# A change to a kernel

A Trainium2 kernel in Tile. Each change is traced through the code before it is run; then its result is given, and at the end why.

## The inputs

From the reference program:

~~~python
D_MODEL = 1024
BATCH = 1
SEQ = 256
DEPTH = 2
DEC_BATCH = 8
DEC_SEQ = 16
PAST_LEN = 256
CHUNK = 64
HEAD_DIM = 64
N_MIXERS = 2
A_HEADS = 16
A_LEFT_CHUNKS = 8
A_REL_CLIP = 128
B_Q_HEADS = 16
B_KV_HEADS = 4
B_WINDOW = 128
B_LEFT_CHUNKS = B_WINDOW // CHUNK
D_FF = 2816
ROPE_THETA = 10000.0
LN_EPS = 1e-5
DEEPNORM_ALPHA = (2.0 * DEPTH) ** 0.25
DEEPNORM_BETA = (8.0 * DEPTH) ** -0.25
N_A_LAYERS = (DEPTH + 1) // 2
N_B_LAYERS = DEPTH // 2
kernel_name = "streaming_chunkband_sinkswa_macaron_step"
_drawn_inputs = setup_inputs
def setup_inputs(seed: int = 0) -> dict:
    key = jax.random.key(seed)
    ks = jax.random.split(key, 16)
    f32 = jnp.float32
    def nrm(k, shape, scale):
        return scale * jax.random.normal(k, shape, f32)
    la = min(A_LEFT_CHUNKS * CHUNK, PAST_LEN)
    lb = min(B_WINDOW, PAST_LEN)
    qkv_b_cols = (B_Q_HEADS + 2 * B_KV_HEADS) * HEAD_DIM
    return {
        "x_prompt": nrm(ks[0], (BATCH, SEQ, D_MODEL), 1.0),
        "x_sample": nrm(ks[1], (DEC_BATCH, DEC_SEQ, D_MODEL), 1.0),
        "cache_a_k": nrm(ks[2], (N_A_LAYERS, DEC_BATCH, la, A_HEADS, HEAD_DIM), 1.0),
        "cache_a_v": nrm(ks[3], (N_A_LAYERS, DEC_BATCH, la, A_HEADS, HEAD_DIM), 1.0),
        "cache_b_k": nrm(ks[4], (N_B_LAYERS, DEC_BATCH, lb, B_KV_HEADS, HEAD_DIM), 1.0),
        "cache_b_v": nrm(ks[5], (N_B_LAYERS, DEC_BATCH, lb, B_KV_HEADS, HEAD_DIM), 1.0),
        "ln_g": 1.0 + nrm(ks[6], (DEPTH, 3, D_MODEL), 0.02),
        "ln_b": nrm(ks[7], (DEPTH, 3, D_MODEL), 0.02),
        "w_ffn_in": nrm(ks[8], (DEPTH, 2, D_MODEL, 2 * D_FF), D_MODEL ** -0.5),
        "w_ffn_down": nrm(ks[9], (DEPTH, 2, D_FF, D_MODEL), DEEPNORM_BETA * D_FF ** -0.5),
        "w_qkv_a": nrm(ks[10], (N_A_LAYERS, D_MODEL, 3 * A_HEADS * HEAD_DIM), D_MODEL ** -0.5),
        "w_o_a": nrm(ks[11], (N_A_LAYERS, A_HEADS * HEAD_DIM, D_MODEL),
                     DEEPNORM_BETA * (A_HEADS * HEAD_DIM) ** -0.5),
        "rel_bias_a": nrm(ks[12], (N_A_LAYERS, A_HEADS, 2 * A_REL_CLIP + 1), 0.5),
        "w_qkv_b": nrm(ks[13], (N_B_LAYERS, D_MODEL, qkv_b_cols), D_MODEL ** -0.5),
        "w_o_b": nrm(ks[14], (N_B_LAYERS, B_Q_HEADS * HEAD_DIM, D_MODEL),
                     DEEPNORM_BETA * (B_Q_HEADS * HEAD_DIM) ** -0.5),
        "sinks_b": nrm(ks[15], (N_B_LAYERS, B_Q_HEADS), 1.0),
    }
def setup_inputs(seed=0):
    import zlib
    import numpy as np
    out = dict(_drawn_inputs(seed))
    spreads = {}
    factors = {'sinks_b': 8.0}
    for name, (base, spread) in spreads.items():
        noise = np.random.default_rng([zlib.crc32(name.encode()), seed]).standard_normal(out[name].shape)
        drawn = base * np.exp(spread * noise) if base else spread * noise
        out[name] = __import__('jax').numpy.asarray(drawn.astype(out[name].dtype))
    for name, factor in factors.items():
        out[name] = (out[name] * factor).astype(out[name].dtype)
    return out
~~~

## The kernel

This version passes the check below. Parts that the changes do not touch are left out, as marked.

~~~python
import math
from contextlib import ExitStack
import numpy as np
import concourse.bass as bass
import concourse.tile as tile
from concourse import mybir
from concourse.masks import make_identity
from concourse._compat import with_exitstack
F32 = mybir.dt.float32
F32R = mybir.dt.float32r
AF = mybir.ActivationFunctionType
ALU = mybir.AluOpType
AX = mybir.AxisListType
PSUM = bass.MemoryType.PSUM
P = 128
D = 1024
KC = D // P
T = 384
NT = T // P
SEQ = 256
DB, DS = 8, 16
PAST = 256
HD = 64
# ... lines 24 to 30 stand in the diff
WINB = 128
ALPHA = 4.0 ** 0.25
EPS = 1e-5
SCALE = HD ** -0.5
NEG = -3.0e38
WARM = 2
@with_exitstack
def encoder_step(ctx, tc, a, o):
    nc = tc.nc
    const = ctx.enter_context(tc.tile_pool(name="const", bufs=1))
    xp = ctx.enter_context(tc.tile_pool(name="xp", bufs=1))
    gp = ctx.enter_context(tc.tile_pool(name="gp", bufs=1))
    stp = ctx.enter_context(tc.tile_pool(name="stp", bufs=4))
    wr = ctx.enter_context(tc.tile_pool(name="wr", bufs=3))
    ps = ctx.enter_context(tc.tile_pool(name="ps", bufs=8, space=PSUM))
    ident = const.tile([P, P], F32, name="ident")
    make_identity(nc, ident)
    mhalf = const.tile([P, 1], F32, name="mhalf")
    nc.gpsimd.memset(mhalf, -0.5)
# ... lines 50 to 70 stand in the diff
                    w = slice(c.start * P, c.stop * P)
                    nc.sync.dma_start(raw[:, w], a["w_first"][k, :, w])
                split(xTf[:, k].rearrange("p (t q) -> p t q", q=P), xh[:, :, k], xl[:, :, k])
# ... lines 74 to 104 stand in the diff
        nc.gpsimd.dma_start(gb[:, 1, :], a["ln_b"][layer, n].partition_broadcast(P))
        return gb
    def to_xT(t):
        for h in range(2):
            pt = bank()
            for j in range(4):
                nc.tensor.transpose(
                    out=pt[:, j * P:(j + 1) * P],
                    in_=x[:, t, (4 * h + j) * P:(4 * h + j + 1) * P],
                    identity=ident,
                )
            split(
                pt.rearrange("p (j q) -> p j q", q=P),
# ... lines 118 to 123 stand in the diff
        for h in range(2):
            sl = slice(h * 512, (h + 1) * 512)
            nc.vector.scalar_tensor_tensor(
                z[:, sl], z[:, sl], alpha, acc[h], op0=ALU.mult, op1=ALU.add
            )
            nc.vector.bn_stats(st[:, h, :], z[:, sl])
        mv = stp.tile([P, 2], F32, name="mv")
        nc.vector.bn_aggr(mv, st.rearrange("p a b -> p (a b)"))
        ve = stp.tile([P, 1], F32, name="ve")
        nc.vector.tensor_scalar(ve, mv[:, 1:2], eps, None, op0=ALU.add)
        rstd = stp.tile([P, 1], F32, name="rstd")
        nc.gpsimd.tensor_tensor(rstd, ve, mhalf, op=ALU.pow)
        for h in range(2):
            sl = slice(h * 512, (h + 1) * 512)
            nc.vector.scalar_tensor_tensor(
                z[:, sl], z[:, sl], mv[:, 0:1], gb[:, 0, sl], op0=ALU.subtract, op1=ALU.mult
            )
            if final and t < NT - 1 and h:
                nc.scalar.mul(z[:, sl], z[:, sl], rstd)
                nc.gpsimd.tensor_tensor(z[:, sl], z[:, sl], gb[:, 1, sl], op=ALU.add)
            else:
                nc.vector.scalar_tensor_tensor(
                    z[:, sl], z[:, sl], rstd, gb[:, 1, sl], op0=ALU.mult, op1=ALU.add
                )
            if final:
                nc.sync.dma_start(o["y"][t, :, sl], z[:, sl])
        if not final:
            pending.append(t)
    pending = []
# ... lines 153 to 172 stand in the diff
            def gated(hf, gate, up, name):
                sg = tp.tile(list(hf.shape), F32, name=name)
                nc.scalar.activation(sg, gate, AF.Silu)
                nc.vector.tensor_tensor(hf, sg, up, op=ALU.mult)
            def in_chunk(j):
# ... lines 178 to 200 stand in the diff
                    q = slice(t * P, (t + 1) * P)
                    pt = bank()
                    for j in range(2):
                        nc.tensor.transpose(out=pt[:, j * P:(j + 1) * P], in_=hf[:, j, :], identity=ident)
                    with tc.high_priority(offset=30):
                        for j in range(2):
                            split(pt[:, j * P:(j + 1) * P], hs[j][0][:, q], hs[j][1][:, q])
                last = None
                for t in range(NT):
                    flush(t)
                    pk = bank()
                    pv = pk.rearrange("p (s f) -> p s f", s=4)
# ... lines 213 to 223 stand in the diff
                    if last:
                        turn(*last)
                    last = t, hf
                for wn in ws:
                    W.done(wn)
                yield
                turn(*last)
# ... lines 231 to 250 stand in the diff
                    W.done(wn)
                for j in range(2):
                    hf = tp.tile([P, T], F32, name="hf")
                    gated(hf, pks[2 * j], pks[2 * j + 1], "sg")
                    hs[j] = hp.tile([P, T], F32R, name="hh"), hp.tile([P, T], F32R, name="hl")
                    split(hf, hs[j][0], hs[j][1])
            if first:
                opening()
                with tc.issue_after(hold(hs[1])):
                    gb = load_gb(layer, n)
# ... lines 261 to 281 stand in the diff
                    if h == 1:
                        flush(t - 1)
                    for j in range(NF - NTAIL, NF):
                        down(j, ws[j], t, h)
                        if t == NT - 1 and h == 1:
# ... lines 287 to 292 stand in the diff
        )
    class Flow:
        def __init__(self, room, width):
            self.room, self.width, self.clock = room, width, 0.0
            self.waiting, self.active, self.done = [], [], set()
        def add(self, needs, takes, unit):
            self.waiting.append((needs, takes, unit))
        def fits(self, takes):
            return all(
                sum(e[2].get(r, 0) for e in self.active) + n <= self.room[r] for r, n in takes.items()
            )
        def step(self, e):
            said = next(e[1], None)
            if said is None:
# ... lines 307 to 312 left out
        def pump(self):
            moved = False
            for e in list(self.active):
                if e[0] <= self.clock and e[4] <= self.done and self.fits(e[3]):
                    self.step(e)
                    moved = True
            for w in list(self.waiting):
                if len(self.active) >= self.width:
                    break
                if w[0] <= self.done and self.fits(w[1]):
                    self.waiting.remove(w)
                    e = [0.0, w[2], {}, {}, set()]
                    self.active.append(e)
                    self.step(e)
# ... lines 327 to 331 left out
        def until(self, *what):
            while not set(what) <= self.done:
                if not self.pump():
                    able = [
                        e for e in self.active
                        if e[4] <= self.done and self.fits({r: n for r, n in e[3].items() if r != "bank"})
# ... lines 338 to 340 left out
                    self.step(e)
    class Mixer:
        def __init__(self, kind, stack):
            self.kind = kind
            self.mp = stack.enter_context(tc.tile_pool(name=f"mp{kind}", bufs=1))
            self.m1 = stack.enter_context(tc.tile_pool(name=f"mo{kind}", bufs=1))
            self.m2 = stack.enter_context(tc.tile_pool(name=f"mq{kind}", bufs=2))
            self.m3 = stack.enter_context(tc.tile_pool(name=f"mr{kind}", bufs=3))
            self.m4 = stack.enter_context(tc.tile_pool(name=f"ms{kind}", bufs=4))
            self.oTp = self.mp.tile([P, KC, SEQ], F32, name=f"oTp{kind}")
            self.whole = set(range(KC))
            self.oTs = self.mp.tile([P, KC, P], F32, name=f"oTs{kind}")
            room = {"bank": 6, "kt": 2, "vc": 3, "s": 4, "bt": 4, "pT": 3, "ob": 2}
            if kind == "b":
                room = {"bank": 6, "sp": 3, "s": 3, "pTp": 2, "pT": 2, "qr": 2}
            self.flow = Flow(room, 6 if kind == "a" else 7)
            self.x_read = False
        def prompt_unit(self, c, qT, kT, v_of, heads, mask_of):
            masks = [mask_of(h) for h in heads]
            yield 0, 2.1, {"bt": 2}, {"bank": 2, "s": 2}
            pks = [bank(), bank()]
            for r in range(2):
                w = slice(64 * r, 64 * r + 64)
                nc.tensor.matmul(pks[r][:, 0:256], qT[w, 128:256], kT[w, 0:256], start=True, stop=True)
            for r in range(2):
                w = slice(64 * r, 64 * r + 64)
                nc.tensor.matmul(pks[r][:, 256:384], qT[w, 0:128], kT[w, 0:128], start=True, stop=True)
            ss = []
            for r in range(2):
                h = heads[r]
                s = self.m4.tile([P, T], F32, name="s")
                nm = stp.tile([P, 2], F32, name="nm")
                scores(s[:, 0:256], pks[r][:, 0:256], masks[r], nm[:, 0:1])
                scores(s[:, 256:384], pks[r][:, 256:384], masks[r][:, 128:256], nm[:, 1:2])
                sm = stp.tile([P, 2], F32, name="sm")
                for i, w in enumerate((slice(0, 256), slice(256, 384))):
# ... lines 377 to 381 left out
                for i, w in enumerate((slice(0, 256), slice(256, 384))):
                    nc.vector.tensor_scalar(s[:, w], s[:, w], rc[:, i:i + 1], None, op0=ALU.mult)
                ss.append(s)
            self.flow.done.add(("sc", c))
            yield 0.65, 2.45, {"bank": 2, "s": 2}, {"bank": 2, "pT": 2}
            pTs = []
            for r in range(2):
                pt = bank()
                for i, j in enumerate((2, 0, 1)):
                    nc.tensor.transpose(
                        out=pt[:, i * P:(i + 1) * P], in_=ss[r][:, j * P:(j + 1) * P], identity=ident
                    )
                pT = self.m3.tile([P, T], F32, name="pT")
                nc.scalar.copy(pT[:, :T], pt[:, :T])
                pTs.append(pT)
            yield 0.65, 0.455, {"bank": 2, "pT": 2}, {"bank": 1}
            po = bank()
            for r in range(2):
                w = slice(64 * r, 64 * r + 64)
                nc.tensor.matmul(po[w, 0:256], v_of(0, heads[r]), pTs[r][:, 0:256], start=True, stop=False)
            for r in range(2):
                w = slice(64 * r, 64 * r + 64)
# ... lines 404 to 407 left out
        def put_prompt(self, c, po):
            self.flow.clock += 0.65
            if self.x_read:
                self.split_prompt(c, po)
            else:
                nc.scalar.copy(self.oTp[:, c], po)
            self.flow.done.add(("p", c))
        def split_prompt(self, c, o):
            self.whole.discard(c)
            split(o.rearrange("p (t q) -> p t q", q=P), xh[:, 0:2, c], xl[:, 0:2, c])
# ... lines 418 to 427 stand in the diff
            for t, ks in [(t, ks) for ks in halves for t in range(2)] + [(2, ks) for ks in halves]:
                if t == 2:
                    self.flow.until(*samples[ks[0] // 4::2])
                    w = slice(ks[0], ks[0] + 4)
                    split(self.oTs[:, w], xh[:, 2, w], xl[:, 2, w])
                if ks[0] == 0:
                    accs[t] = [bank(), bank()]
                for k in ks:
                    if t == 0:
# ... lines 437 to 439 left out
                        ws[k] = W.take()
                    project(k, ws[k], t)
                    if t == 2:
                        W.done(ws[k])
                    self.flow.slot(1.3)
                if ks[0]:
                    with tc.high_priority(offset=5):
                        layer_norm(t, accs[t], ALPHA, EPS, gb, False)
                else:
# ... lines 449 to 462 stand in the diff
                for t in range(NT):
                    if first:
                        flush(t)
                    for i in range(KC // per):
                        if first and 2 * i == KC // per:
                            flush(t + 1)
                        products(i, t)
                        if whole and t == NT - 1:
                            W.done(ws[i])
                    each(t, acc[t])
                if not whole:
                    for wn in ws:
                        W.done(wn)
                return
            for i in range(KC // per):
                ws.append(W.take())
                for t in range(NT):
                    products(i, t)
                W.done(ws[i])
            for t in range(NT):
                each(t, acc[t])
    def mixer_a():
        with ExitStack() as st:
# ... lines 486 to 488 left out
            v = m.mp.tile([P, NT, D], F32, name="va")
# ... lines 490 to 494 left out
            def v_half(g):
                c = slice(512 * g, 512 * g + 512)
                def keep(t, acc):
                    nc.scalar.copy(v[:, t, c], acc)
                    nc.scalar.dma_start(o["av"][t, :, c], v[:, t, c])
                m.natural(512, keep, first=g == 0)
                flow.done.add(("v", g))
            def mask_of(h):
                bt = m.m4.tile([P, SEQ], F32, name="bt")
                nc.sync.dma_start(bt, a["bias_p"][h])
                return bt
            def qk(c):
                if c >= 2:
# ... lines 508 to 520 stand in the diff
                            flow.slot(1.95)
                    W.done(wn)
                    if s == 0:
                        qT = m.m2.tile([P, SEQ], F32, name="qTa")
                        nc.scalar.mul(qT, pk[:, 0:SEQ], SCALE)
                        pv = pk[:, SEQ:T].rearrange("p (b q) -> p b q", q=DS)
                        nc.scalar.mul(qbd[0:64, c, :, 0:DS], pv[0:64], SCALE)
                        nc.scalar.mul(qbd[64:P, c, :, DS:2 * DS], pv[64:P], SCALE)
                    else:
                        kT = m.m2.tile([P, T], F32, name="kTa")
                        nc.scalar.copy(kT, pk[:, :T])
                        nc.scalar.dma_start(o["akT"][c], kT)
                        nc.scalar.copy(kTs[:, c, :], pk[:, SEQ:T])
                        flow.done.add(("qk", c))
                        units[c] = qT, kT
            units = {}
            def prompt(c):
                qT, kT = units[c]
# ... lines 539 to 541 left out
            def sample(b, g):
# ... lines 543 to 552 left out
                pk = bank()
                for j in range(4):
                    nc.tensor.matmul(
                        pk[32 * j:32 * j + 32, 0:n], qbd[:, 4 * g + j, b, :], kt[:, j, :], start=True, stop=True
                    )
                s = m.m4.tile([P, T], F32, name="s")
                nm = stp.tile([P, 1], F32, name="nms")
                scores(s[:, :n], pk[:, :n], bs[:, g, :], nm)
# ... lines 561 to 565 left out
                pt = bank()
                for i in range(2):
                    nc.tensor.transpose(out=pt[:, i * P:(i + 1) * P], in_=s[:, i * P:(i + 1) * P], identity=ident)
                nc.tensor.transpose(out=pt[0:DS, PAST:PAST + P], in_=s[:, PAST:n], identity=ident)
                pT = m.m3.tile([P, T], F32, name="pT")
                nc.scalar.copy(pT[:, :PAST], pt[:, :PAST])
                nc.scalar.copy(pT[0:DS, PAST:PAST + P], pt[0:DS, PAST:PAST + P])
                yield 0.35, 1.78, {"vc": 1, "bank": 1, "pT": 1}, {"bank": 1, "ob": 1}
                po = bank()
                for i in range(3):
                    for j in range(4):
                        w = slice(i * P + 32 * j, i * P + 32 * j + 32)
                        d = slice(j * P, (j + 1) * P)
# ... lines 579 to 589 left out
                pv = pq[:, :P].rearrange("p (j r q) -> p j r q", j=4, r=2)
                w = slice(b * DS, b * DS + DS)
                for r in range(2):
                    e = slice(64 * r, 64 * r + 64)
                    nc.scalar.copy(m.oTs[e, 4 * g:4 * g + 4, w], pv[e, :, r, :])
                flow.done.add(("s", b, g))
            def add_p(c):
                flow.add({("qk", c), ("v", c // 4)}, {"bt": 2}, prompt(c))
            def add_s(b, g):
                flow.add({("qk", max(4 * g - 1, 0))}, {"kt": 1}, sample(b, g))
# ... lines 600 to 629 left out
    def mixer_b(sunk):
        with ExitStack() as st:
# ... lines 632 to 663 left out
            def keys(t, acc):
# ... lines 665 to 667 left out
                pt = bank()
# ... lines 669 to 684 left out
            def queries(t, c, acc):
# ... lines 686 to 690 left out
                pt = bank()[:, 0:HD * nh]
# ... lines 692 to 706 left out
            def prompt(c):
                g = c // 4
                pks = [bank(), bank()]
# ... lines 710 to 738 left out
                for h, js in enumerate(((0, 1, 2, 4), (3, 5))):
                    pt = bank()
                    for i, j in enumerate(js):
                        nc.tensor.transpose(
                            out=pt[:, i * P:(i + 1) * P], in_=sp[:, j * P:(j + 1) * P], identity=ident
                        )
                    nc.scalar.copy(
                        pT[:, 4 * h:4 * h + len(js)].rearrange("p j r q -> p (j r q)"), pt[:, 0:len(js) * P]
# ... lines 747 to 749 left out
                for t, js in enumerate((slice(0, 4), slice(4, 6))):
                    for r in range(2):
                        w = slice(64 * r, 64 * r + 64)
# ... lines 753 to 763 left out
            def sample(b, g):
                pk = bank()[:, 0:2 * n].rearrange("p (i k) -> p i k", i=2)
                for i in range(2):
                    for r in range(2):
                        w = slice(64 * r, 64 * r + 64)
                        nc.tensor.matmul(
                            pk[w, i, :], qs[w, g, b + i].rearrange("p j q -> p (j q)"), kc[w, b + i, g, :],
# ... lines 771 to 773 left out
                nc.vector.tensor_reduce(nm, pk, axis=AX.X, op=ALU.max, negate=True)
# ... lines 775 to 777 left out
                for i in range(2):
                    nc.scalar.activation(
                        s[:, i], pk[:, i], AF.Exp, bias=nm[:, i:i + 1], accum_out=sm[:, i:i + 1]
# ... lines 781 to 783 left out
                nc.vector.tensor_tensor(sm, sm, es, op=ALU.add)
                rc = stp.tile([P, 2], F32, name="rc")
                nc.vector.reciprocal(rc, sm)
                for i in range(2):
                    nc.vector.tensor_scalar(s[:, i], s[:, i], rc[:, i:i + 1], None, op0=ALU.mult)
                yield 0.5, 3.5, {"bank": 1, "s": 1}, {"bank": 1, "pT": 1}
                pt = bank()
                for i in range(2):
                    nc.tensor.transpose(out=pt[:, i * P:(i + 1) * P], in_=s[:, i, 0:P], identity=ident)
                for i in range(2):
                    nc.tensor.transpose(
                        out=pt[0:DS, (2 + i) * P:(3 + i) * P], in_=s[:, i, P:n], identity=ident
                    )
                pT = m.m2.tile([P, 512], F32, name="pT")
                nc.scalar.copy(pT[:, 0:2 * P], pt[:, 0:2 * P])
                nc.vector.tensor_copy(pT[0:DS, 2 * P:], pt[0:DS, 2 * P:])
                yield 0.45, 0.7, {"bank": 1, "pT": 1}, {"bank": 1}
                po = bank()[:, 0:P].rearrange("p (i m) -> p i m", i=2)
                for i in range(2):
                    for l in range(2):
                        for r in range(2):
                            w = slice(64 * r, 64 * r + 64)
                            u = slice((2 * l + i) * P + 64 * r, (2 * l + i) * P + 64 * r + 64)
                            d = slice(P * g + 64 * r, P * g + 64 * r + 64)
# ... lines 808 to 811 left out
                for i in range(2):
                    w = slice((b + i) * DS, (b + i) * DS + DS)
                    nc.scalar.copy(m.oTs[:, 4 * g:4 * g + 4, w], po[:, i, :].rearrange("p (j q) -> p j q", q=DS))
                flow.done.add(("s", b, g))
            def add_p(c):
                flow.add({("k", 0), ("k", 1), ("q", 0, c), ("q", 1, c)}, {"bank": 2, "sp": 1}, prompt(c))
            def add_s(b, g):
                flow.add({("k", 2)} | {("q", 2, 4 * g + j) for j in range(4)}, {"bank": 1, "s": 1}, sample(b, g))
            def take_q(t, acc):
                flow.add(set(), {"qr": 1}, queries(t, 0, acc))
            def take_kv(t, acc):
                flow.add(set(), {"qr": 1}, keys(t, acc[:, 0:KVB * HD]))
                nc.scalar.copy(v[:, t, :], acc[:, KVB * HD:])
                if t >= 1:
                    nc.scalar.dma_start(o["bv"][t - 1], v[:, t, :])
            def take_q2(t, acc):
                flow.waiting.insert(t, (set(), {"qr": 1}, queries(t, 4, acc)))
            m.natural(512, take_q, first=True)
# ... lines 830 to 840 left out
            m.finish(gb, [("s", b, g) for b in range(0, DB, 2) for g in range(2)])
    order = ffn_order(0, 0)
    w = a["w_qk_a"]
    for g in range(2):
        order += [a["w_v_a"][g, i] for i in range(KC // 2)]
        order += [w[s, c] for c in range(4 * g, 4 * g + 4) for s in range(2)]
    order += [a["w_o_a"][k] for k in range(KC)]
    order += ffn_order(0, 1) + ffn_order(1, 0)
    order += [a["w_qkv_b"][c, i] for c in range(3) for i in range(KC // 2)]
# ... lines 850 to 865 stand in the diff
        mixer_a()
    ffn(0, 1, 2)
    ffn(1, 0, 0)
    mixer_b(sunk)
    ffn(1, 1, 2, final=True)
def _layout(i):
    c = np.ascontiguousarray
    f = {k: np.asarray(v) for k, v in i.items()}
    x = np.concatenate([f["x_prompt"].reshape(SEQ, D), f["x_sample"].reshape(DB * DS, D)])
    w_in = f["w_ffn_in"].reshape(2, 2, KC, P, 2, NF, P)
# ... lines 876 to 885 left out
    pair = np.array([8 * g + 4 * r + j for g in range(2) for j in range(4) for r in range(2)])
    wqb = np.concatenate([wqb[:, :D].reshape(D, HB, HD)[:, pair].reshape(D, D), wqb[:, D:]], axis=1)
    wqkv = np.concatenate([wqb[:, :512], wqb[:, D:], wqb[:, 512:D]], axis=1)
    wob = f["w_o_b"][0].reshape(HB, HD, D)[pair]
    half = HD // 2
    pos = np.concatenate([np.arange(SEQ), PAST + np.arange(DB * DS) % DS]).astype(np.float32)
    inv = np.float32(10000.0) ** (-np.arange(half, dtype=np.float32) / np.float32(half))
# ... lines 893 to 895 left out
    return {
        "x": c(x.reshape(NT, P, D)),
        "xT": c(x.T.reshape(KC, P, T).transpose(1, 0, 2)),
        "w_in": c(w_in.transpose(0, 1, 5, 4, 3, 2, 6).reshape(2, 2, NF, 2, P, KC * P)),
        "w_first": c(
            w_in[0, 0, :, :, :, 0:2].transpose(0, 1, 3, 2, 4).reshape(KC, P, 4 * P)
        ),
        "w_down": c(f["w_ffn_down"].reshape(2, 2, NF, P, D)),
# ... lines 904 to 917 left out
        "rope": c(rope.reshape(2, NT, P, HD).transpose(2, 0, 1, 3).astype(np.float32)),
    }
_OUTS = {
    "y": (NT, P, D),
    "akT": (8, P, T),
    "av": (NT, P, D),
# ... lines 924 to 926 left out
def kernel(**inputs):
# ... lines 928 to 930 left out
    data = _layout(inputs)
# ... lines 932 to 940 left out
    y = y.reshape(T, D)
    ak = akT.reshape(D, T).T
    av = av.reshape(T, D)
# ... lines 944 to 955 left out
~~~

## The check

Each version is built for the chip and then run in the instruction-level simulator with its race detector on. The run must end, and the outputs must be finite and agree with the reference within bounds. A version can fail by a data race, a semaphore race, a deadlock, NaN or inf, wrong values, a read of memory that it has not written, or a refusal by the build. The simulator fills memory that was never written with NaN and refuses most reads of bytes that still belong to an earlier tile. Tile gives a tile its slot at its first write; tiles of one tag take their slots in the order in which the code first writes them, while other ready work may be reordered; a deadlock over slots is found when the kernel is built.

## Change 1, to the kernel above

~~~diff
--- before.py
+++ after.py
@@ -24,7 +24,10 @@
 FF = 2816
 NF = FF // P
 NTAIL = 4
-RING = 8
+RING = 16
+UNIT = 512
+PLAIN = 4
+HQ = 64
 HA = 16
 HB, KVB = 16, 4
 CLIP = 128
@@ -50,21 +53,57 @@
     x = xp.tile([P, NT, D], F32, name="x")
     xh = xp.tile([P, NT, KC, P], F32R, name="xh")
     xl = xp.tile([P, NT, KC, P], F32R, name="xl")
-    ring_h = xp.tile([P, RING, 1024], F32R, name="ring_h")
-    ring_l = xp.tile([P, RING, 1024], F32R, name="ring_l")
+    ring_h = xp.tile([P, RING, UNIT], F32R, name="ring_h")
+    ring_l = xp.tile([P, RING, UNIT], F32R, name="ring_l")
     def bank():
         return ps.tile([P, 512], F32, name="bank")
     def split(src, hi, lo):
         nc.scalar.copy(hi, src)
         nc.vector.tensor_tensor(lo, src, hi.bitcast(F32), op=ALU.subtract)
+    class Chunk:
+        names = ("A11", "A12", "S2", "S1", "S3", "A22", "S4")
+        def __init__(self, ffn, gate, up):
+            self.ffn, self.src = ffn, (gate, up)
+        def make(self, name, hi, lo):
+            def add(out, p, q):
+                nc.vector.tensor_tensor(out, p, q, op=ALU.add)
+            if name == "A11":
+                raw = W.pairs.tile([P, 4, UNIT], F32, name="pair")
+                for s in range(2):
+                    nc.sync.dma_start(raw[:, 2 * s:2 * s + 2, :].rearrange("p a f -> p (a f)"), self.src[s])
+                self.a11, self.a12, self.a21, self.a22 = (raw[:, i, :] for i in range(4))
+                self.s1 = W.pairs.tile([P, UNIT], F32, name="s1")
+                split(self.a11, hi, lo)
+                add(self.s1, self.a21, self.a22)
+            elif name == "A12":
+                split(self.a12, hi, lo)
+                self.s3 = self.a21
+                add(self.s3, self.a11, self.a21)
+            elif name == "S2":
+                self.s2 = self.a11
+                add(self.s2, self.s1, self.a11)
+                split(self.s2, hi, lo)
+            elif name == "S1":
+                split(self.s1, hi, lo)
+            elif name == "S3":
+                split(self.s3, hi, lo)
+            elif name == "A22":
+                split(self.a22, hi, lo)
+            else:
+                add(self.a12, self.s2, self.a12)
+                split(self.a12, hi, lo)
     class Weights:
-        def __init__(self, order):
-            self.order, self.ready, self.used, self.free = order, 0, 0, [False] * len(order)
+        def __init__(self, jobs):
+            self.jobs, self.ready, self.used, self.units = jobs, 0, 0, 0
+            self.free, self.at, self.ffn, self.pairs = [], [], None, None
         def first(self):
             assert self.ready == 0
+            ring = [r[:, 0:8, :].rearrange("p (s a) f -> p s a f", a=2) for r in (ring_h, ring_l)]
             for k in range(KC):
-                raw = self.slabs[:, k]
-                f = slice(k * P, (k + 1) * P)
+                if k % 2 == 0:
+                    raws = wr.tile([P, 1024], F32, name="raw")
+                raw = raws[:, k % 2 * UNIT:(k % 2 + 1) * UNIT]
+                f = slice(k % 4 * P, (k % 4 + 1) * P)
                 nc.sync.dma_start(xTf[:, k, :], a["xT"][:, k, :])
                 cuts = (0, 1, 4) if k == 0 else (0, 4)
                 for c in map(slice, cuts[:-1], cuts[1:]):
@@ -74,31 +113,54 @@
                 for c in map(slice, cuts[:-1], cuts[1:]):
                     w = slice(c.start * P, c.stop * P)
                     split(
-                        raw[:, w].rearrange("p (s f) -> p s f", f=P), ring_h[:, c, f], ring_l[:, c, f]
-                    )
-            self.ready = 4
+                        raw[:, w].rearrange("p (s f) -> p s f", f=P), ring[0][:, c, k // 4, f], ring[1][:, c, k // 4, f]
+                    )
+            self.ready, self.units, self.at, self.free = 4, 8, [range(2 * i, 2 * i + 2) for i in range(4)], [False] * 8
         def ahead(self):
-            while self.ready < len(self.order) and (self.ready < RING or self.free[self.ready - RING]):
-                i = self.ready % RING
-                raw = wr.tile([P, 1024], F32, name="raw")
-                nc.sync.dma_start(raw, self.order[self.ready])
-                split(raw, ring_h[:, i, :], ring_l[:, i, :])
+            while self.ready < len(self.jobs):
+                job = self.jobs[self.ready]
+                chunk = isinstance(job, tuple)
+                if chunk and job[0].ffn != self.ffn:
+                    return
+                us = range(self.units, self.units + (job if isinstance(job, int) else 1 if chunk else 2))
+                if any(u >= RING and not self.free[u - RING] for u in us):
+                    return
+                self.at.append(us)
+                self.units = us.stop
+                self.free += [isinstance(job, int)] * len(us)
                 self.ready += 1
+                u = us.start % RING
+                if chunk:
+                    job[0].make(job[1], ring_h[:, u, :], ring_l[:, u, :])
+                elif not isinstance(job, int):
+                    raw = wr.tile([P, 1024], F32, name="raw")
+                    nc.sync.dma_start(raw, job)
+                    if u + 2 <= RING:
+                        split(raw.rearrange("p (a f) -> p a f", a=2), ring_h[:, u:u + 2, :], ring_l[:, u:u + 2, :])
+                    else:
+                        for h in range(2):
+                            split(raw[:, h * UNIT:(h + 1) * UNIT], *self.half(self.ready - 1, h))
         def take(self):
             self.ahead()
+            while isinstance(self.jobs[self.used], int):
+                self.used += 1
             n = self.used
             assert n < self.ready
             self.used += 1
             return n
-        def tile(self, n):
-            return ring_h[:, n % RING, :], ring_l[:, n % RING, :]
+        def half(self, n, h):
+            u = self.at[n][h] % RING
+            return ring_h[:, u, :], ring_l[:, u, :]
+        def slab(self, n, k):
+            return tuple(r[:, k % 4 * P:(k % 4 + 1) * P] for r in self.half(n, k // 4))
         def done(self, n):
-            self.free[n] = True
+            for u in self.at[n]:
+                self.free[u] = True
             self.ahead()
-    def mm3(out, lh, ll, rh, rl, first, last):
-        nc.tensor.matmul(out, lh, rh, start=first, stop=False)
-        nc.tensor.matmul(out, lh, rl, start=False, stop=False)
-        nc.tensor.matmul(out, ll, rh, start=False, stop=last)
+    def mm3(out, lh, ll, rh, rl, first, last, partial=False):
+        nc.tensor.matmul(out, lh, rh, start=first, stop=False, skip_group_check=partial)
+        nc.tensor.matmul(out, lh, rl, start=False, stop=False, skip_group_check=partial)
+        nc.tensor.matmul(out, ll, rh, start=False, stop=last, skip_group_check=partial)
     def load_gb(layer, n):
         gb = gp.tile([P, 2, D], F32, name="gb")
         nc.gpsimd.dma_start(gb[:, 0, :], a["ln_g"][layer, n].partition_broadcast(P))
@@ -118,6 +180,22 @@
                 xh[:, t, 4 * h:4 * h + 4, :],
                 xl[:, t, 4 * h:4 * h + 4, :],
             )
+            if comb:
+                if h == 0:
+                    xf = comb[0][2].tile([P, KC, P], F32, name="xf")
+                nc.scalar.copy(xf[:, 4 * h:4 * h + 4, :].rearrange("p k q -> p (k q)"), pt)
+        if comb:
+            combine(xf[:, 0:4, :], xf[:, 4:8, :], t)
+    comb = []
+    def combine(b1, b2, t):
+        ch, cl, _ = comb[0]
+        b11, b12, b21, b22 = b1[:, :, 0:HQ], b1[:, :, HQ:P], b2[:, :, 0:HQ], b2[:, :, HQ:P]
+        nc.vector.tensor_tensor(b11, b11, b12, op=ALU.subtract)
+        nc.vector.tensor_tensor(b12, b22, b12, op=ALU.subtract)
+        nc.vector.scalar_tensor_tensor(b22, b11, -1.0, b22, op0=ALU.mult, op1=ALU.subtract)
+        nc.vector.scalar_tensor_tensor(b21, b22, -1.0, b21, op0=ALU.mult, op1=ALU.subtract)
+        for i, f in enumerate((b11, b22, b12, b21)):
+            split(f, ch[:, i, :, t, :], cl[:, i, :, t, :])
     def layer_norm(t, acc, alpha, eps, gb, final):
         z = x[:, t]
         st = stp.tile([P, 2, 6], F32, name="st")
@@ -153,20 +231,59 @@
     def flush(t):
         while pending and pending[0] <= t:
             to_xT(pending.pop(0))
+    STEPS = ("A11", "A12", None, "S2", "S1", None, "S3", None, None, "A22", "S4", None)
+    def ffn_plan(layer, which):
+        w_in = a["w_in"][layer, which]
+        downs = iter([(j, t, h) for j in range(NF - NTAIL) for t in range(NT) for h in range(2)])
+        n = (NF - NTAIL) * 2 * NT
+        steps, set_ = [], 0
+        for j in range(2, NF):
+            if j < PLAIN:
+                steps.append((j, None))
+                steps += [next(downs) for _ in range(2 * NT)]
+                set_ += 2 * NT
+                continue
+            chunk = Chunk((layer, which), w_in[j, 0], w_in[j, 1])
+            left = (n - 2 * NT * (PLAIN - 2)) * (j - PLAIN + 1) // (NF - PLAIN) + 2 * NT * (PLAIN - 2) - set_
+            set_ += left
+            for i, name in enumerate(STEPS):
+                if name:
+                    steps.append((j, (chunk, name)))
+                elif left:
+                    steps.append(next(downs))
+                    left -= 1
+            steps += [next(downs) for _ in range(left)]
+        assert next(downs, None) is None
+        return steps
     def ffn_order(layer, which):
         w_in, w_down = a["w_in"][layer, which], a["w_down"][layer, which]
-        order = []
-        for j in range(NF):
-            order += [w_in[j, 0], w_in[j, 1]]
-            if 2 <= j < NF - NTAIL + 2:
-                order.append(w_down[j - 2])
-        return order + [w_down[j] for j in range(NF - NTAIL, NF)]
+        order, seen = [w_in[j, s] for j in range(2) for s in range(2)], -1
+        for step in ffn_plan(layer, which):
+            if len(step) == 3:
+                if step[0] > seen:
+                    seen = step[0]
+                    order.append(w_down[seen])
+            elif step[1]:
+                order.append(step[1])
+            else:
+                order += [w_in[step[0], s] for s in range(2)]
+        order += [w_down[j] for j in range(NF - NTAIL, NF)]
+        n = sum(1 if isinstance(o, tuple) else 2 for o in order)
+        return order + ([-n % RING] if n % RING else [])
     gate = []
     def hold(h):
         seen = stp.tile([P, 1], F32, name="seen")
         return nc.gpsimd.tensor_copy(seen, h[1][:, 0:1].bitcast(F32)).ins
     def ffn(layer, which, n, first=False, final=False):
-        with tc.tile_pool(name="hp", bufs=NTAIL + 2) as hp, tc.tile_pool(name="tp", bufs=2) as tp:
+        with ExitStack() as pools:
+            hp = pools.enter_context(tc.tile_pool(name="hp", bufs=NTAIL + 2))
+            tp = pools.enter_context(tc.tile_pool(name="tp", bufs=2))
+            cp = pools.enter_context(tc.tile_pool(name="cp", bufs=1))
+            W.pairs = pools.enter_context(tc.tile_pool(name="pairs", bufs=2))
+            W.ffn = (layer, which)
+            comb[:] = [[cp.tile([P, 4, KC // 2, NT, HQ], F32R, name=n) for n in ("ch", "cl")] + [cp]]
+            if first:
+                start_up(tp)
             gb = None if first else load_gb(layer, n)
             hs = {}
             accs = [[None, None] for _ in range(NT)]
@@ -178,23 +295,78 @@
                 pp = []
                 for s in range(2):
                     wn = W.take()
-                    hi, lo = W.tile(wn)
-                    hi = hi.rearrange("p (k f) -> p k f", k=KC)
-                    lo = lo.rearrange("p (k f) -> p k f", k=KC)
                     pk = bank()[:, :T]
                     pv = pk.rearrange("p (t q) -> p t q", q=P)
                     for k in range(KC):
-                        mm3(pv, hi[:, k], lo[:, k], xh[:, :, k], xl[:, :, k], k == 0, k == KC - 1)
+                        mm3(pv, *W.slab(wn, k), xh[:, :, k], xl[:, :, k], k == 0, k == KC - 1)
                     pp.append(pk)
                     W.done(wn)
                 hf = tp.tile([P, T], F32, name="hf")
                 gated(hf, pp[0], pp[1], "sg")
                 hs[j] = hp.tile([P, T], F32R, name="hh"), hp.tile([P, T], F32R, name="hl")
                 split(hf, hs[j][0], hs[j][1])
+            def halves(b):
+                return b.rearrange("p (t a q) -> p a t q", a=2, q=HQ)
+            def chunk_step(j, name):
+                if name == "A11":
+                    hv["x"], hv["y"] = bank()[:, 0:T // 2], bank()[:, 0:T // 2]
+                    hv["hf"] = tp.tile([P, T], F32, name="hf")
+                    hv["sg"] = tp.tile([P, 2, T // 2], F32, name="sg")
+                    hv["up"] = tp.tile([P, T // 2], F32, name="up")
+                    hs[j] = hp.tile([P, T], F32R, name="hh"), hp.tile([P, T], F32R, name="hl")
+                X, Y, sg, up = hv["x"], hv["y"], hv["sg"], hv["up"]
+                hf = halves(hv["hf"])
+                out = Y if name in ("A11", "S2", "S3", "A22") else X
+                wn = W.take()
+                hi, lo = W.half(wn, 0)
+                for k in range(KC // 2):
+                    f = slice(k * P, (k + 1) * P)
+                    if name in ("S1", "S2", "S3", "A22"):
+                        i = ("S1", "S2", "S3", "A22").index(name)
+                        rh, rl = (c[:, i, k].rearrange("p t q -> p (t q)") for c in comb[0][:2])
+                        ov = out
+                    else:
+                        kk, q = (k, 0) if name == "A11" else (k + 4, 0) if name == "A12" else (k + 4, HQ)
+                        rh, rl = (c[:, :, kk, q:q + HQ] for c in (xh, xl))
+                        ov = out.rearrange("p (t q) -> p t q", q=HQ)
+                    mm3(
+                        ov, hi[:, f], lo[:, f], rh, rl, k == 0 and name in ("A11", "A12", "S1"),
+                        k == KC // 2 - 1, partial=True,
+                    )
+                W.done(wn)
+                def kept(name):
+                    b = tp.tile([P, T // 2], F32, name=name)
+                    nc.scalar.copy(b, Y)
+                    hv[name] = b
+                def gated_half(i, u):
+                    nc.vector.scalar_tensor_tensor(
+                        hf[:, i], u.rearrange("p (t q) -> p t q", q=HQ), -1.0,
+                        sg[:, i].rearrange("p (t q) -> p t q", q=HQ), op0=ALU.mult, op1=ALU.mult,
+                    )
+                def summed(out, kept):
+                    nc.vector.tensor_tensor(out, X, hv[kept], op=ALU.add)
+                if name == "A11":
+                    kept("p1")
+                elif name == "A12":
+                    summed(sg[:, 0], "p1")
+                    nc.scalar.activation(sg[:, 0], sg[:, 0], AF.Silu)
+                elif name == "S2":
+                    kept("u2")
+                elif name == "S3":
+                    kept("u3")
+                    summed(up, "u3")
+                elif name == "A22":
+                    gated_half(0, Y)
+                elif name == "S4":
+                    summed(sg[:, 1], "u2")
+                    nc.scalar.activation(sg[:, 1], sg[:, 1], AF.Silu)
+                    gated_half(1, up)
+                    split(hv["hf"], hs[j][0], hs[j][1])
+            hv = {}
             def first_chunks():
                 ws = [W.take() for _ in range(4)]
-                r = ws[0] % RING
-                assert r + 4 <= RING
+                r = W.at[ws[0]].start % RING
+                assert r + 8 <= RING
                 for j in range(2):
                     hs[j] = hp.tile([P, T], F32R, name="hh"), hp.tile([P, T], F32R, name="hl")
                 def turn(t, hf):
@@ -213,11 +385,12 @@
                     for k in range(KC):
                         if k == 4:
                             flush(t + 1)
-                        f = slice(k * P, (k + 1) * P)
-                        mm3(
-                            pv, xh[:, t, k], xl[:, t, k], ring_h[:, r:r + 4, f], ring_l[:, r:r + 4, f],
-                            k == 0, k == KC - 1,
+                        f = slice(k % 4 * P, (k % 4 + 1) * P)
+                        rh, rl = (
+                            b[:, r:r + 8, :].rearrange("p (s a) f -> p s a f", a=2)[:, :, k // 4, f]
+                            for b in (ring_h, ring_l)
                         )
+                        mm3(pv, xh[:, t, k], xl[:, t, k], rh, rl, k == 0, k == KC - 1)
                     pv = pk.rearrange("p (c s f) -> p c s f", c=2, s=2)
                     hf = tp.tile([P, 2, P], F32, name="hf2")
                     gated(hf, pv[:, :, 0, :], pv[:, :, 1, :], "sg2")
@@ -231,20 +404,17 @@
                 yield
             def down(j, wn, t, h):
                 hh, hl = hs[j]
-                hi, lo = W.tile(wn)
                 q = slice(t * P, (t + 1) * P)
-                c = slice(h * 512, (h + 1) * 512)
                 if accs[t][h] is None:
                     accs[t][h] = bank()
-                mm3(accs[t][h], hh[:, q], hl[:, q], hi[:, c], lo[:, c], j == 0, j == NF - 1)
+                mm3(accs[t][h], hh[:, q], hl[:, q], *W.half(wn, h), j == 0, j == NF - 1)
             def opening():
                 ws = [W.take() for _ in range(4)]
                 pks = [bank()[:, :T] for _ in ws]
                 for k in range(KC):
-                    f = slice(k * P, (k + 1) * P)
-                    for s, pk in enumerate(pks):
+                    for wn, pk in zip(ws, pks):
                         mm3(
-                            pk.rearrange("p (t q) -> p t q", q=P), ring_h[:, s, f], ring_l[:, s, f],
+                            pk.rearrange("p (t q) -> p t q", q=P), *W.slab(wn, k),
                             xh[:, :, k], xl[:, :, k], k == 0, k == KC - 1,
                         )
                 for wn in ws:
@@ -261,21 +431,33 @@
             else:
                 fc = first_chunks()
                 next(fc)
-            for j in range(2, NF):
-                in_chunk(j)
-                if first and j < 2 + NT:
+            wd = {}
+            for step in ffn_plan(layer, which):
+                if len(step) == 3:
+                    j, t, h = step
+                    if j not in wd:
+                        wd[j] = W.take()
+                    down(j, wd[j], t, h)
+                    if t == NT - 1 and h == 1:
+                        W.done(wd[j])
+                    continue
+                j, job = step
+                if job:
+                    chunk_step(j, job[1])
+                    if job[1] != "S4":
+                        continue
+                else:
+                    in_chunk(j)
+                if first and j == 2:
+                    for t in range(NT):
+                        combine(*(xTf[:, i:i + 4, t * P:(t + 1) * P] for i in (0, 4)), t)
+                if first and PLAIN <= j < PLAIN + NT:
                     with tc.issue_after(hold(hs[j])):
-                        nc.gpsimd.dma_start(x[:, j - 2, :], a["x"][j - 2])
+                        nc.gpsimd.dma_start(x[:, j - PLAIN, :], a["x"][j - PLAIN])
                 if first and j == 8:
                     gate.append(hold(hs[j]))
                 if j == 2 and not first:
                     next(fc)
-                if j < NF - NTAIL + 2:
-                    wn = W.take()
-                    for t in range(NT):
-                        for h in range(2):
-                            down(j - 2, wn, t, h)
-                    W.done(wn)
             ws = {j: W.take() for j in range(NF - NTAIL, NF)}
             for t in range(NT):
                 for h in range(2):
@@ -287,6 +469,8 @@
                             W.done(ws[j])
                 with tc.high_priority(offset=20):
                     layer_norm(t, accs[t], 2.0 * ALPHA, 4.0 * EPS, gb, final)
+            comb.clear()
+            W.ffn = None
     def scores(out, products, bias, least):
         nc.vector.tensor_tensor_reduce(
             out, products, bias, scale=-1.0, scalar=-NEG, op0=ALU.add, op1=ALU.min, accum_out=least
@@ -418,10 +602,8 @@
         def finish(self, gb, samples):
             accs = {}
             def project(k, wn, t):
-                hi, lo = W.tile(wn)
                 for h in range(2):
-                    c = slice(h * 512, (h + 1) * 512)
-                    mm3(accs[t][h], xh[:, t, k], xl[:, t, k], hi[:, c], lo[:, c], k == 0, k == KC - 1)
+                    mm3(accs[t][h], xh[:, t, k], xl[:, t, k], *W.half(wn, h), k == 0, k == KC - 1)
             ws = [None] * KC
             self.x_read = True
             halves = (range(0, KC // 2), range(KC // 2, KC))
@@ -449,14 +631,14 @@
                     flush(t - 2)
         def natural(self, n, each, first=False, whole=False):
             per = 1024 // n
+            assert per == 2
             ws, acc = [], [None] * NT
             def products(i, t):
                 if i == 0:
                     acc[t] = bank()[:, 0:n]
-                hi, lo = W.tile(ws[i])
                 for j in range(per):
-                    k, c = per * i + j, slice(j * n, (j + 1) * n)
-                    mm3(acc[t], xh[:, t, k], xl[:, t, k], hi[:, c], lo[:, c], k == 0, k == KC - 1)
+                    k = per * i + j
+                    mm3(acc[t], xh[:, t, k], xl[:, t, k], *W.half(ws[i], j), k == 0, k == KC - 1)
                 self.flow.slot(1.3)
             if first or whole:
                 ws = [W.take() for _ in range(KC // per)]
@@ -508,13 +690,10 @@
                     flow.until(("sc", c - 2))
                 for s in range(2):
                     wn = W.take()
-                    hi, lo = W.tile(wn)
-                    hi = hi.rearrange("p (k f) -> p k f", k=KC)
-                    lo = lo.rearrange("p (k f) -> p k f", k=KC)
                     pk = bank()
                     for k in range(KC):
                         mm3(
-                            pk[:, :T].rearrange("p (t q) -> p t q", q=P), hi[:, k], lo[:, k], xh[:, :, k], xl[:, :, k],
+                            pk[:, :T].rearrange("p (t q) -> p t q", q=P), *W.slab(wn, k), xh[:, :, k], xl[:, :, k],
                             k == 0, k == KC - 1,
                         )
                         if k % 4 == 3:
@@ -850,16 +1029,14 @@
     order += [a["w_o_b"][k] for k in range(KC)]
     order += ffn_order(1, 1)
     W = Weights(order)
-    with tc.tile_pool(name="ini", bufs=1) as ini:
-        xTf = ini.tile([P, KC, T], F32, name="xTf")
-        W.slabs = ini.tile([P, KC, 4 * P], F32, name="slabs")
-        warm = ini.tile([P, 512], F32, name="warm")
+    xTf = x.rearrange("p t d -> p (t d)").rearrange("p (k n) -> p k n", k=KC)
+    def start_up(pool):
+        warm = pool.tile([P, 512], F32, name="warm")
         nc.vector.memset(warm, 0.0)
         idle = bank()
         for _ in range(WARM):
             nc.tensor.matmul(idle, warm[:, 0:P], warm, start=True, stop=True)
         W.first()
-        W.ahead()
     ffn(0, 0, 0, first=True)
     with tc.issue_after(gate[0]):
         sunk = load_sinks()
~~~

### Trace

1. Hunks in order.
 - Constants: `RING` 8→16, with `UNIT = 512`, `PLAIN = 4` and `HQ = 64`.
 - `ring_h`/`ring_l` become [P,16,512]. `Chunk` adds tags `pair` and `s1` in `W.pairs`.
 - `Weights` counts ring units (`units`, `at`, `free`). `first`, `ahead`, `half` and `slab` follow from it.
 - `mm3` gains `partial`.
 - `to_xT` optionally writes `xf` and calls `combine`, which writes `ch`/`cl`.
 - `ffn_plan` and `ffn_order` interleave chunk jobs and downs and pad with an int job.
 - `ffn` opens pools `cp` and `pairs`, sets `comb`, and adds `chunk_step` (banks X and Y; tags `up`, `p1`, `u2`, `u3`). `comb.clear()` stands at its end.
 - `finish`, `natural` and `qk` read through `half`/`slab`.
 - `xTf` becomes a view of `x`. `start_up` takes `warm` from `tp`.

2. Ring bytes: 16·512·4 = 32768 per tile, equal to 8·1024·4. `first` views units 0..7 as `(s a)`, a = 2, and writes [s, k//4, k%4·128]. `slab(n,k)` reads `half(n,k//4)` at the same columns. These agree.

3. Does a job straddle the ring badly? `first_chunks` asserts `r + 8 <= RING`. Each ffn is padded to a multiple of 16 units. Mixer a has 8+16+8 = 32 jobs, or 64 units, so `ffn(0,1)` starts at 0. Mixer b has 12+8 = 20 jobs, or 40 units, so `ffn(1,1)` starts at 8, and 8+8 = 16 passes. A two-unit job at u = 15 takes the `else` branch. Closed.

4. Is the seven-product algebra right? All weight sums use add, so the second row is effectively the negated `up`. Then s1 = −S1, s2 = −S2, s3 = S3 and s4 = A12+s2 = S4. `combine` gives b11 = −T1, b12 = T3, b22 = −(b11)−b22 = T1−B22 = −T2, and b21 = T2−B21 = T4.
 - Y: A11 gives P1, S2 gives U2, S3 gives U3, and A22 gives U3−P4 = C21.
 - X: A12 gives P2, and `sg[:, 0]` = P2+P1 = C11. X restarts at S1 with P5, `up` = P5+U3 = C22, and after S4 `sg[:, 1]` = P5+P3+U2 = C12.
 - `gated_half` multiplies by −1.0, which undoes the negation. Closed.

5. Do the partial sums survive the reads? `start` is set only for A11, A12 and S1 at k = 0. X and Y are separate banks, so no other `first_mm` clears their bits. The Trainium skill says of PSUM that a synchronised read of a partial sum inside a group is allowed, and Tile supplies the waits. Closed.

6. Banks: six in `accs` plus X and Y make 8, equal to `bufs=8`. Plain chunks j = 2 and 3 use two banks as before. Closed.

7. `hp` has 6 buffers. Downs total 18·6 = 108: 12 in j = 2,3 and 96 over 18 chunks. On entering j = 4, hs 0 and 1 are done and 2..4 live. On entering j = 21, 12+⌊96·17/18⌋ = 102, so 0..16 are done and 17..21 live, which is five. It fits.

8. SBUF bytes per partition during an ffn.
 - x, xh, xl: 3·12288 = 36864. Rings: 65536. ident and mhalf: about 544. gb: 8192. wr: 12288. Sum 123424.
 - hp: 12·1536 = 18432. tp: 2·(1536+1536+1024+1024+4·768) = 16384. In the first ffn, `warm` replaces `hf2`/`sg2` at the same size.
 - cp: 2·12288+4096 = 28672. pairs: 2·(8192+2048) = 20480. Sum 83968.
 - Total 207392 against about 208 KiB, leaving about 5,400. `stp` is a handful of tiny tags times four, plausibly under 2 KiB. Tight, but it appears to fit; hidden tags leave a small doubt.

9. `xTf` aliases `x`. `x[:, j - PLAIN, :]` is loaded at j = 4..6, after `combine` ran on `xTf` at j = 2, and Tile orders that write after the reads. In `ffn(0,0)`, `combine` runs for t = 0,1,2, so `ch`/`cl` are complete before j = 4. Closed for the first ffn.

10. Who writes `ch`/`cl` in a later ffn? There are two call sites: the `if first and j == 2` loop, and `to_xT` under `if comb:`. A later ffn depends on `to_xT` running for t = 0, 1 and 2 after its own `comb[:] = [[cp.tile(...)...]]`. Is every t still pending at that point?

11. `mixer_a` before `ffn(0,1)`: `comb.clear()` ended `ffn(0,0)`, so `comb` is empty throughout the mixer. In `finish` the order of (t, half) is (0,0),(1,0),(0,1),(1,1),(2,0),(2,1). `layer_norm(0)` and `layer_norm(1)` run at the third and fourth trips and append 0 and 1 to `pending`. At (2,0) the `else` branch calls `flush(t - 2)`, that is `flush(0)`. `pending[0] <= 0`, so `to_xT(0)` runs with `comb` empty and writes xh and xl only. On entry to `ffn(0,1)`, `pending` is [1, 2].

12. In `ffn(0,1)`, `first_chunks` calls `flush(0)`, which does nothing, then `flush(1)` and `flush(2)`. `combine` fills t = 1 and t = 2 of the fresh `ch`/`cl`. Nothing writes `ch[:, :, :, 0, :]` before the chunks read it. At j = 4, step "S2" reads `c[:, i, k].rearrange("p t q -> p (t q)")`, all 192 columns, so t = 0's 64 columns are included.

13. Could old bytes serve? `cp` was closed with the first ffn's ExitStack, mixer pools were opened in between, and this is a new tile. Even the same address would hold another tile's bytes, with another layer's data.

14. The remaining ffns show the same defect more widely. The tail of `ffn(0,1)` runs `flush(t - 1)` at h = 1, so t = 0 and 1 are combined into the old `ch`. `ffn(1,0)` allocates new tiles and finds only t = 2 pending, so t = 0 and 1 are missing. `ffn(1,1)` after mixer b lacks t = 0 again through `finish`.

15. Forecast: the algebra, ring, banks and pool slots hold, and space is close but seems to fit. The fault of steps 11 and 12 is met on every schedule: the first S2 matmul of `ffn(0,1)` reads columns of `ch`/`cl` that no earlier instruction wrote in that tile. The expected failure is a refused read of unwritten or foreign bytes. NaN downstream is the alternative sign if the read were let through, and a refusal for space is a lesser possibility.

Verdict before the run: it reads memory that it has not written, or goes out of bounds (chance of passing: 4 in 100).

### Result

The version read memory that it had not written, or went out of bounds.

~~~text
RuntimeError: Attempt to read data for sbuf tensor ch_5556 (id: 579) accessed memory that's potentially conflicting with
  - qbda_3422 (line 675, id: 278)
~~~

## Trying a fix

Steps 11 and 12 found it: `ch_5556` (id 579) is read where `ffn(0, 1)` never combined t = 0, and the bytes still belong to `qbda_3422` (id 278, line 675) of the mixer. Step 14's tail flush before `ffn(1, 0)` is mended too.

~~~diff
--- before.py
+++ after.py
@@ -462,5 +462,5 @@
             for t in range(NT):
                 for h in range(2):
-                    if h == 1:
+                    if h == 1 and which == 0:
                         flush(t - 1)
                     for j in range(NF - NTAIL, NF):
@@ -628,6 +628,4 @@
                     with tc.high_priority(offset=5):
                         layer_norm(t, accs[t], ALPHA, EPS, gb, False)
-                else:
-                    flush(t - 2)
         def natural(self, n, each, first=False, whole=False):
             per = 1024 // n
~~~

Each later ffn with `which` 1, and `ffn(1, 0)`, now enters with 0, 1 and 2 pending, so `first_chunks` flushes and combines all three before j = 4. Tails ahead of a mixer still flush early. No tile or byte is added; `to_xT(0)` only takes its two banks later. What remains is a fault hidden behind the first: a race, or rounding of the seven-product form. Chance of passing: 80 in 100.

The patched version passed the check.

The run confirms that the patched version, not run on a chip, passes; neither hunk was tested alone. The patch cures the fault and keeps the seven-product change. It gives up the early transposes of t = 0 in `finish` and of t = 0 and 1 in the tail of `ffn(0, 1)`.

The forecast's "only takes its two banks later" is too narrow: after a mixer `to_xT(0)` now also writes `xf` and calls `combine`, and before `ffn(1, 0)` the call `to_xT(1)` moves as well.

## Why change 1 failed

The deciding rule, that most reads must not meet another tile's bytes, is the check's, shown by the message. In the passing kernel the early flush was safe: it had only `xh` and `xl` to fill, and these live in `xp` throughout. `ch` and `cl` are new in every ffn.

A chip would be harmed: by the code the products take stale operands (not run).

The trace in hindsight. The forecast was right, and by the real cause. Steps 11 and 12 decided it, and step 13 foresaw another tile's bytes, which the message confirms. Its words "another layer's data" are loose: `qbda` is a tile of `mixer_a`, which runs between the two ffns of layer 0. Recounted and holding: 207392 bytes, 108 downs, 102 before the last chunk, 40 units in mixer b.

Step 8 left a doubt over hidden tags; since the simulator was reached, the space does fit. The further gaps of step 14, t = 0 and 1 in `ffn(1, 0)` and t = 0 in `ffn(1, 1)`, were not shown by a run of their own; the patched version has neither, since all three tiles are still pending when each of these ffns begins.

To carry over. When a change adds a derived copy that is filled as a side effect of an existing deferred step, list every call of that step and check that each call whose data a reader of the copy needs runs while that reader's tile exists, or fill the copy elsewhere.
